# A change to a kernel

A Trainium2 kernel in Tile. Each change is traced through the code before it is run; then its result is given, and at the end why.

## The inputs

From the reference program:

~~~python
D_MODEL = 1024
BATCH = 1
SEQ = 512
DEPTH = 1
HEAD_DIM = 64
FOX_HEADS = 8
FOX_WIDTH = FOX_HEADS * HEAD_DIM
DIFF_HEADS = 4
DIFF_QK_WIDTH = DIFF_HEADS * 2 * HEAD_DIM
DIFF_V_DIM = 2 * HEAD_DIM
DIFF_V_WIDTH = DIFF_HEADS * DIFF_V_DIM
IN_WIDTH = 3 * FOX_WIDTH + FOX_HEADS + 2 * DIFF_QK_WIDTH + DIFF_V_WIDTH + 2 * D_MODEL
MEM_LEN = 256
CROSS_HEADS = 4
CROSS_WIDTH = CROSS_HEADS * HEAD_DIM
N_GROUPS = 4
EXPERTS_PER_GROUP = 8
N_EXPERTS = N_GROUPS * EXPERTS_PER_GROUP
TOP_K = 2
D_FF_EXPERT = 512
MOE_BLOCK = 256
Q_BLOCK = 128
ROPE_THETA = 10000.0
NORM_EPS = 1e-6
SUBLN_EPS = 1e-5
FGATE_BIAS_INIT = 3.0
kernel_name = 'hybrid_fox_diffattn_hmoe_block'
~~~

The reference program's inputs, by name, type and shape:

~~~text
x: float32 [1, 512, 1024]
mem: float32 [1, 256, 1024]
positions: int32 [1, 512]
g_mix: float32 [1, 1024]
w_in: float32 [1, 1024, 5128]
b_fgate: float32 [1, 8]
w_branch_a: float32 [1, 512, 1024]
w_branch_b: float32 [1, 512, 1024]
w_out: float32 [1, 1024, 1024]
lambda_q1: float32 [1, 64]
lambda_k1: float32 [1, 64]
lambda_q2: float32 [1, 64]
lambda_k2: float32 [1, 64]
g_diff_sub: float32 [1, 128]
g_cross: float32 [1, 1024]
g_mem: float32 [1, 1024]
w_cq: float32 [1, 1024, 256]
w_ckv: float32 [1, 1024, 512]
w_co: float32 [1, 256, 1024]
g_ffn: float32 [1, 1024]
w_group: float32 [1, 1024, 4]
b_group: float32 [1, 4]
w_expert: float32 [1, 1024, 32]
b_expert: float32 [1, 32]
w_exp_gate: float32 [1, 32, 1024, 512]
w_exp_up: float32 [1, 32, 1024, 512]
w_exp_down: float32 [1, 32, 512, 1024]
g_final: float32 [1024]
~~~

## The kernel

This version passes the check below. Parts that the changes do not touch are left out, as marked.

~~~python
import math
from contextlib import ExitStack
from fractions import Fraction
import concourse.bass as bass
import concourse.tile as tile
from concourse import mybir
from concourse.bass import ds
from concourse._compat import with_exitstack
F32 = mybir.dt.float32
F32R = mybir.dt.float32r
BF = mybir.dt.bfloat16
I32 = mybir.dt.int32
AF = mybir.ActivationFunctionType
OP = mybir.AluOpType
AX = mybir.AxisListType
P = 128
D = 1024
S = 512
NT = S // P
# ... lines 20 to 22 left out
CAP = 64
# ... lines 24 to 40 left out
):
    nc = tc.nc
    V, A, PE, G = nc.vector, nc.scalar, nc.tensor, nc.gpsimd
    cp = ctx.enter_context(tc.tile_pool(name="cp", bufs=1))
    pgp = ctx.enter_context(tc.tile_pool(name="pgp", bufs=NPG))
    ps = ctx.enter_context(tc.tile_pool(name="ps", bufs=1, space=bass.MemoryType.PSUM))
# ... lines 47 to 51 left out
    def page(shape, dt, name):
        return pgp.tile(list(shape), dt, name=name, tag="pg")
    bufs = {"w": 7, "pt": 5, "xn": 3, "tiny": 32, "ld": NLD}
# ... lines 55 to 62 left out
    def bank(name, tag):
        return ps.tile([P, 512], F32, name=name, tag=tag, bufs={"a": 2, "s": 4, "y": 2}[tag])
# ... lines 65 to 67 left out
    X = [page([P, 2, D], F32, f"x{i}") for i in range(2)]
# ... lines 69 to 86 left out
    XT = [page([P, 2, KD, P], F32, f"xT{i}") for i in range(2)]
# ... lines 88 to 92 left out
    class Stream:
# ... lines 94 to 101 left out
        def load(self, upto):
            while self.loaded < min(upto, 2 * len(self.spec), self.done + self.ahead.get(self.loaded // 2, NLD)):
# ... lines 104 to 106 left out
                if i in self.land:
                    if j == 0:
                        self.land[i] = page([P, k, n], F32, f"wr{i}")
# ... lines 110 to 117 left out
        def split(self, upto):
            while self.done < min(upto, 2 * len(self.spec)):
                i, j = divmod(self.done, 2)
                self.load(self.done + 1)
                _, k, n = self.spec[i]
                if j == 0:
                    self.hl[i] = [self.new.get((i, u), page)([P, k, n], F32R, f"w{u}{i}") for u in "hl"]
# ... lines 125 to 142 left out
        V.tensor_tensor(lo, src, hi.bitcast(F32), op=OP.subtract)
# ... lines 144 to 174 left out
    V.tensor_scalar(identf, jp, 0.0, None, op0=OP.is_equal)
# ... lines 176 to 179 left out
    onesb = c2.tile([P, P], BF, name="onesb")
# ... lines 181 to 200 left out
        V.scalar_tensor_tensor(t, yf, v, yf, op0=OP.mult, op1=OP.mult)
        V.tensor_scalar(t, t, -0.5, 1.5, op0=OP.mult, op1=OP.add)
        y2 = tiny([P, 1], f"{name}_z") if y2 is None else y2
        V.tensor_tensor(y2, yf, t, op=OP.mult)
        return y2
    def rms_stat(src, name, pool=False, out=None):
        junk = work([P, D], BF, name + "_j")
        ss = tiny([P, 1], name + "_ss")
        A.activation(junk, src, AF.Square, accum_out=ss)
        ln = tiny([P, 1], name + "_ln")
        A.activation(ln, ss, AF.Ln, scale=1.0 / D, bias=epsd)
        r0 = tiny([P, 1], name + "_r0")
        A.activation(r0, ln, AF.Exp, scale=-0.5)
        v = tiny([P, 1], name + "_v")
        if not pool:
            V.tensor_scalar(v, ss, 1.0 / D, 1e-6, op0=OP.mult, op1=OP.add)
            return newton(r0, v, name, out)
        G.tensor_scalar(v, ss, 1.0 / D, 1e-6, op0=OP.mult, op1=OP.add)
        t, y = tiny([P, 1], name + "_t"), tiny([P, 1], name + "_z")
        G.tensor_tensor(t, r0, v, op=OP.mult)
        G.tensor_tensor(t, t, r0, op=OP.mult)
        G.tensor_scalar(t, t, -0.5, 1.5, op0=OP.mult, op1=OP.add)
        G.tensor_tensor(y, r0, t, op=OP.mult)
        return y
    def t4(dst, src, n=4):
        for j in range(n):
            PE.transpose(dst[:, j * P:(j + 1) * P], src[:, j * P:(j + 1) * P], identf)
    def mm3(o, lh, ll, rh, rl, first, last):
        PE.matmul(o, lh, rh, start=first, stop=False)
        PE.matmul(o, lh, rl, start=False, stop=False)
        PE.matmul(o, ll, rh, start=False, stop=last)
# ... lines 232 to 234 left out
    HH = [page([P, 4, S], F32R, f"hh{q}") for q in range(2)]
    HL = [page([P, 4, S], F32R, f"hl{q}") for q in range(2)]
    def hk(H, k, sl=slice(0, S)):
        return H[k // 4][:, k % 4, sl]
    fv = page([P, NT, 512], F32, "fv")
# ... lines 240 to 264 left out
    def h_stat():
        ss, ln, r0, v, w = (tiny([P, NT], f"nx_{n}") for n in "slrvw")
        for t in range(NT):
            junk = work([P, D], BF, f"nx{t}_j")
            if t < NT - 1:
                A.activation(junk, xt(t), AF.Square, accum_out=ss[:, t:t + 1])
            else:
                V.tensor_tensor_reduce(junk, xt(t), xt(t), 1.0, 0.0, OP.mult, OP.add, ss[:, t:t + 1])
        A.activation(ln, ss, AF.Ln, scale=1.0 / D, bias=epsd)
        A.activation(r0, ln, AF.Exp, scale=-0.5)
        V.tensor_scalar(v, ss, 1.0 / D, 1e-6, op0=OP.mult, op1=OP.add)
        V.tensor_tensor(w, r0, v, op=OP.mult)
        V.tensor_tensor(w, w, r0, op=OP.mult)
        V.tensor_scalar(w, w, -0.5, 1.5, op0=OP.mult, op1=OP.add)
        V.tensor_tensor(rT, r0, w, op=OP.mult)
    warm = bank("warm", "a")
    for i in range(14):
        PE.matmul(warm[:, 0:P], identf, identf, start=True, stop=True)
# ... lines 283 to 308 left out
    for k in range(KD):
        PE.matmul(pz[0:16, :], lg[:, k, :], hk(HH, k), start=(k == 0), stop=False)
        PE.matmul(pz[0:16, :], lg[:, k, :], hk(HL, k), start=False, stop=(k == KD - 1))
    pR = bank("pR", "y")
    for t in range(NT):
        PE.matmul(pR[:, t * P:(t + 1) * P], rT[:, t:t + 1].to_broadcast([P, P]), identf, start=True, stop=True)
# ... lines 315 to 320 left out
    def fox_unit(c, w, j):
        if c not in fqk:
            fqk[c] = [page([P, 2, 2, S], F32R, f"fqk{c}{u}") for u in "hl"]
# ... lines 324 to 333 left out
    for t in range(NT):
        PE.transpose(pzt[:, t * 16:t * 16 + 16], zT[:, t * P:(t + 1) * P], identf[0:16, 0:16])
# ... lines 336 to 348 left out
    V.scalar_tensor_tensor(logf, zf, 0.0, lna, op0=OP.min, op1=OP.subtract)
    trif = c1.tile([P, P], F32, name="trif")
    V.tensor_scalar(trif, jp, 0.0, None, op0=OP.is_ge)
    identb = c1.tile([P, P], BF, name="identb")
    V.tensor_scalar(identb, jp, 0.0, None, op0=OP.is_equal)
    maskb = c1.tile([P, P], BF, name="maskb")
    V.tensor_scalar(maskb, jp, 0.0, NEG, op0=OP.is_gt, op1=OP.mult)
    ltb = c2.tile([P, P], BF, name="ltb")
    V.tensor_scalar(ltb, jp, 0.0, None, op0=OP.is_ge)
# ... lines 358 to 364 left out
    V.tensor_tensor(sel8, jm, jm2, op=OP.add)
# ... lines 366 to 368 left out
    for u in range(NT):
        PE.matmul(pc[:, 8 * u:32], onesf if u else trif, logf[:, 0:NT - u].rearrange("p t c -> p (t c)"),
# ... lines 371 to 376 left out
    for t in range(NT):
        PE.transpose(pct[0:8, t * P:(t + 1) * P], cq[:, t, :], identf)
# ... lines 379 to 389 left out
    def rotary_angles():
        G.tensor_scalar(gcc, gcc, 0.125, None, op0=OP.mult)
        G.tensor_tensor(wr, wr, gfc[:, :, None].to_broadcast([P, KD, 36]), op=OP.mult)
        rot["sc"] = page([P, 16, P], F32, "rt")
# ... lines 394 to 459 left out
        V.scalar_tensor_tensor(lam, es[0], LAM0, es[1], op0=OP.add, op1=OP.subtract)
    YAH = page([P, 4, S], F32R, "yah")
    YAL = page([P, 4, S], F32R, "yal")
    def qk_mm(banks, rows, d, j, q0, n):
        for u, w in ((0, 0), (0, 1), (1, 0)):
            for o, r0 in zip(banks, rows):
                r = slice(r0, r0 + 64)
                PE.matmul(o[:, 0:n], d[u][r, 0, j, q0:q0 + P], d[w][r, 1, j, 0:n], start=(u + w == 0), stop=False)
    class Fox:
# ... lines 469 to 471 left out
        def prep(self):
            st = Fox.state[self.pr] = {"cb": big(f"cb{self.pr}", (P, 2, S))}
            for i in range(2):
                o = bank(f"cbp{self.pr}{i}", "s")
                h = 2 * self.pr + i
                PE.matmul(o, sel8[:, h:h + 1].to_broadcast([64, P]), cT, start=True, stop=True)
                A.activation(st["cb"][:, i, :], o, AF.Copy)
        def scores(self):
# ... lines 480 to 483 left out
            for i in range(2):
                PE.matmul(self.banks[i][:, b * P:n], identb, maskb, start=False, stop=True)
        def soft(self):
            pr, b, n = self.pr, self.b, self.n
            st = Fox.state[pr]
            self.p = [work([P, S], F32, f"S{pr}{b}{i}") for i in range(2)]
            mx = tiny([P, 2], f"mx{pr}{b}")
            for i in range(2):
                V.tensor_tensor_reduce(self.p[i][:, 0:n], self.banks[i][:, 0:n], st["cb"][:, i, 0:n], 1.0, -3.0e38,
# ... lines 493 to 502 left out
        def combine(self):
            ri = tiny([P, 2], f"ri{self.pr}{self.b}")
            V.reciprocal(ri, self.ls)
            for i in range(2):
                p = self.p[i][:, 0:self.n]
                V.tensor_scalar(p, p, ri[:, i:i + 1], None, op0=OP.mult)
# ... lines 509 to 518 left out
        def av(self):
            pr, b = self.pr, self.b
            st = Fox.state[pr]
            if b == 0:
                st["y"] = bank(f"yo{pr}", "y")
            for j in range(b + 1):
                for i in range(2):
                    h = 2 * pr + i
                    PE.matmul(st["y"][64 * i:64 * i + 64, b * P:(b + 1) * P], fv[:, j, h * 64:h * 64 + 64],
                              self.pt[i][:, j * P:(j + 1) * P], start=(b + j == 0), stop=(j == b),
                              skip_group_check=True)
            if b == NT - 1:
                return lambda: lambda: split(YAH[:, pr, :], YAL[:, pr, :], st["y"])
# ... lines 532 to 539 left out
    def rope_unit(g, w, j):
        if g not in dqk:
            dqk[g] = [page([P, 2, 2, S], F32R, f"dqk{g}{u}") for u in "hl"]
        h, l = (t[:, w, j] for t in dqk[g])
        nm = f"r{g}{w}{j}"
        def evac(j, o):
# ... lines 546 to 548 left out
            def rest():
                sw = bank(nm + "s", "a")
                PE.matmul(sw, swp, h, start=True, stop=False)
                PE.matmul(sw, swp, l, start=False, stop=True)
# ... lines 553 to 559 left out
    class Diff:
# ... lines 561 to 563 left out
        def scores(self):
# ... lines 565 to 569 left out
            for i in range(4):
                PE.matmul(self.banks[i][:, b * P:n], identb, maskb, start=False, stop=True)
# ... lines 572 to 585 left out
        def combine(self):
            g, b, n = self.g, self.b, self.n
            ri = tiny([P, 4], f"dr{g}{b}")
            V.reciprocal(ri, self.ls)
            rl = tiny([P, 4], f"dm{g}{b}")
            V.tensor_scalar(rl, ri, lam, None, op0=OP.mult)
            for u in range(2):
                p1, p2 = self.p[2 * u], self.p[2 * u + 1]
                V.tensor_scalar(p2[:, 0:n], p2[:, 0:n], rl[:, 2 * u + 1:2 * u + 2], None, op0=OP.mult)
                V.scalar_tensor_tensor(p1[:, 0:n], p1[:, 0:n], ri[:, 2 * u:2 * u + 1], p2[:, 0:n],
                                       op0=OP.mult, op1=OP.subtract)
# ... lines 597 to 606 left out
        def av(self):
# ... lines 608 to 611 left out
            for u in range(2):
                h = 2 * g + u
                for j in range(b + 1):
                    PE.matmul(yo[:, b % 2, u], self.pt[u][:, j * P:(j + 1) * P], dv[:, j, h * P:(h + 1) * P],
# ... lines 616 to 630 left out
        def finish(self):
            g, b = self.g, self.b
            pt = bank(f"tz{g}{b}", "a")
            for u in range(2):
                for hh in range(2):
                    PE.transpose(pt[:, (2 * hh + u) * P:(2 * hh + u + 1) * P], self.yn[:, 2 * u + hh, :], identf)
# ... lines 637 to 645 left out
    def mem_load():
        M["x"] = page([P, 2, D], F32, "mt")
        nc.sync.dma_start(M["x"], mem[0].rearrange("(t p) d -> p t d", p=P))
        M["g"] = gvec(g_mem, "gb_mem")
    def mem_stat():
        ss = tiny([P, 2], "nm_ss")
        for t in range(2):
            junk = work([P, D], BF, f"nm{t}_j")
            A.activation(junk, M["x"][:, t], AF.Square, accum_out=ss[:, t:t + 1])
# ... lines 655 to 658 left out
    def mem_trans(t):
        if t == 0:
            M["h"] = page([P, KD, MEM], F32R, "mth")
            M["l"] = page([P, KD, MEM], F32R, "mtl")
# ... lines 663 to 670 left out
    def kv_unit(i, j):
        if "k" not in M:
            M["k"] = page([P, 4, MEM], F32R, "kch")
# ... lines 674 to 700 left out
    def gate_unit(br_, c, j):
        key = (br_, c // 2)
        if key not in GT:
            GT[key] = page([P, 4, S], F32, f"g{br_}{c // 2}")
# ... lines 705 to 710 left out
    def branch_unit(br_, c, j):
# ... lines 712 to 716 left out
        def evac(between=None):
# ... lines 718 to 721 left out
            if not MH:
                for i in range(2):
                    MH[i] = page([P, KD, S // 2], F32R, f"mh{i}")
                    ML[i] = page([P, KD, S // 2], F32R, f"ml{i}")
# ... lines 726 to 781 left out
    its = [Fox(pr, b) for pr in range(4) for b in range(NT)] + [Diff(g, b) for g in range(2) for b in range(NT)]
# ... lines 783 to 787 left out
    prev = fin = done = rows = None
    W.lazy = True
    Fox(0, 0).prep()
    for n, it in enumerate(its):
# ... lines 792 to 799 left out
        fin2 = prev.av() if prev is not None else None
# ... lines 801 to 808 left out
        if n == 7:
            dv = page([P, NT, 512], F32, "dv")
        it.combine()
# ... lines 812 to 832 left out
        if n == 15:
            YB["h"] = page([P, 4, S], F32R, "ybh")
            YB["l"] = page([P, 4, S], F32R, "ybl")
        done, prev, fin = prev, it, fin2
# ... lines 837 to 840 left out
    fin2 = prev.av()
# ... lines 842 to 845 left out
    prev.scale()
# ... lines 847 to 849 left out
    while units:
# ... lines 851 to 856 left out
        if n == 4:
            X = [page([P, 2, D], F32, f"xr{i}") for i in range(2)]
# ... lines 859 to 865 left out
    bufs = {"w": 1, "tiny": 32, "q": 2, "qt": 1, "y": 2, "hT": 2, "R": NT}
# ... lines 867 to 869 left out
    def out_unit(t, c, *more):
# ... lines 871 to 876 left out
        for u in (t, *more):
            if more:
                out_part(o[u], u, wh, wl, KD - 1)
            xs = xt(u)[:, 256 * c:256 * c + 256]
            V.tensor_tensor(xs, o[u], xs, op=OP.add)
# ... lines 882 to 906 left out
    def cross_scores(t):
        CX["s", t] = banks = [bank(f"cs{t}{i}", "s") for i in range(2)]
        q, k = CX["qt", t], M["k"]
        for m in range(2):
            for u, w in ((0, 0), (0, 1), (1, 0)):
                for i in range(2):
                    r = slice(64 * i, 64 * i + 64)
                    PE.matmul(banks[i][:, m * MEM:(m + 1) * MEM], q[r, u, m], k[r, 2 * w + m], start=(m + u + w == 0),
# ... lines 915 to 942 left out
    def cross_av(t):
        yo = bank(f"cy{t}", "y")
        for m in range(2):
            for j in range(2):
                for i in range(2):
                    h = 2 * m + i
                    PE.matmul(yo[64 * i:64 * i + 64, m * P:m * P + P], M["v"][:, j, h * 64:h * 64 + 64],
# ... lines 950 to 953 left out
    def cross_out(t):
        wh, wl = W.hl[c_co]
        y = CX["yT", t]
        for c in range(2):
# ... lines 958 to 960 left out
            xs = xt(t)[:, sl]
            V.tensor_tensor(xs, o, xs, op=OP.add)
    L = cp.tile([P, NT, 36], F32, name="L")
    def ffn_split(t):
        if t % 2 == 0:
            for u in "hl":
                CX[u, t // 2] = page([P, 2, D], F32R, f"hn{u}{t // 2}")
# ... lines 968 to 970 left out
        V.scalar_tensor_tensor(l, xt(t), r, h.bitcast(F32), op0=OP.mult, op1=OP.subtract)
# ... lines 972 to 979 left out
    def router(t):
        hT = CX["hT", t]
        o = bank(f"lg{t}", "yyaa"[t])
        for k in range(KD):
            PE.matmul(o[0:36, 0:P], wr[:, k], hT[:, k], start=(k == 0), stop=(k == KD - 1))
# ... lines 985 to 987 left out
    def router_t(t):
        o = bank(f"lgt{t}", "yyaa"[t])
        PE.transpose(o[:, 0:36], CX["lT", t], identf[0:36, 0:36])
        V.scalar_tensor_tensor(L[:, t], o[:, 0:36], CX["nf", t], br, op0=OP.mult, op1=OP.add)
    def iota(shape, pattern, base, mult, name, pool=cp):
# ... lines 993 to 1003 left out
    identr = cp.tile([NE, NE], BF, name="identr")
    G.tensor_copy(identr, identf[0:NE, 0:NE])
    Mb = cp.tile([P, NT, NE], BF, name="Mb")
# ... lines 1007 to 1022 left out
        def compare(out, v, k, op, by=None):
# ... lines 1024 to 1047 left out
    def ranks(t):
        if t == 0:
            CX["pr"] = bank("pr", "y")
        for u in range(t + 1):
            PE.matmul(CX["pr"][:, t * NE:(t + 1) * NE], ltb if u == t else onesb, Mb[:, u], start=(t == 0),
# ... lines 1053 to 1059 left out
    def gather(q, kb, t, o, first):
        for u in "hl":
            PE.matmul(o, CX[u, t // 2][:, t % 2, kb * P:(kb + 1) * P], GQ[q][:, t].rearrange("p e s -> p (e s)"),
# ... lines 1063 to 1117 left out
    for step in """T0 N0 U20 Q0 U21 K0 T1 N1 U30 U22 W Q1 S0 M0 K1 U23 U31 N2 T2 S1 P0 Q2 M1 U32 A0 U33 K2 T3 O0 N3 S2
        M2 Q3 P1 X0 K3 F0 A1 S3 M3 P2 R0 O1 L0 P3 F1 z0.0 A2 X1 z0.1 z0.2 z0.3 z0.4
        z0.5 A3 z0.6 z0.7 z0.8 O2 z0.9 z0.10 z0.11 E E E E R1 z0.12 z0.13 H0 X2 F2 L1 r0 O3 o0 z1.0 z1.1 H1 z1.2 z1.3
# ... lines 1121 to 1126 left out
        elif f == "E":
            EX.load(page)
# ... lines 1129 to 1141 left out
    for n in range(len(EX.pool), RING):
        EX.load(page2 if 10 <= n < 10 + NPG2 else page)
    pr = CX["pr"]
    for u in range(NT):
        PE.matmul(pr[:, NT * NE:NT * NE + NE], onesb, Mb[:, u], start=False, stop=(u == NT - 1),
# ... lines 1147 to 1162 left out
        V.tensor_reduce(gw, ge, axis=AX.X, op=OP.add)
# ... lines 1164 to 1166 left out
        V.scalar_tensor_tensor(gw, ex, 1.0, gw, op0=OP.add, op1=OP.mult)
        V.reciprocal(gw, gw)
        V.tensor_tensor(ex, gw, ex, op=OP.mult)
# ... lines 1170 to 1172 left out
        V.tensor_tensor(ws[0], ws[0], ws[1], op=OP.add)
        split(whl[:, :, :, 0], whl[:, :, :, 1], ws[0])
    WS = {}
    mA = mt([P, 5, 256], "A", F32, 1)
    def gather_out(q, kb, o):
        if kb == 0:
            XG[q] = page([P, KD, QUAD * CAP], F32, "xg")
# ... lines 1180 to 1196 left out
        V.tensor_tensor(off, a, n, op=OP.subtract)
# ... lines 1198 to 1202 left out
        V.tensor_tensor(b, off, a, op=OP.subtract)
# ... lines 1204 to 1212 left out
        V.tensor_tensor(rk, rk, zz, op=OP.add)
        V.tensor_tensor(n, n, b, op=OP.add)
# ... lines 1215 to 1227 left out
    def run_gather(r, kb):
# ... lines 1229 to 1232 left out
        for t in range(NT):
            for u in "hl":
                PE.matmul(o, CX[u, t // 2][:, t % 2, kb * P:(kb + 1) * P], CX["G", r][:, t, 0:n],
                          start=(t == 0 and u == "h"), stop=(t == NT - 1 and u == "l"))
        A.activation(CG[0][:, kb, 0:n], o, AF.Copy, scale=gfc[:, kb:kb + 1])
    def windows(p):
        q, qi = divmod(p, 2)
        XG[q] = XG[0]
        for a in range(2):
# ... lines 1242 to 1244 left out
            s0 = (2 * qi + a) * CAP
            A.activation(XG[0][:, :, s0:s0 + CAP], CG[0][:, :, ds(w, CAP)], AF.Copy)
    def slot_weights(q):
        o = bank("ws", "s")
        for i in range(2):
            for t in range(NT):
                PE.matmul(o[:, 4 * i:4 * i + 4], GQ[q][:, t, 2 * i:2 * i + 2].rearrange("p e s -> p (e s)"),
# ... lines 1252 to 1258 left out
    def gate_up(gu, xg, w, i):
        for j in range(2):
            for f in range(2):
                PE.matmul(gu[64 * f:64 * f + 64, :], xg(2 * i + j), w[:, :, j, 256 * f:256 * f + 256],
# ... lines 1263 to 1275 left out
    def down(hT, w, f, y, js=(0, 1)):
        for j in js:
            for a in range(len(hT)):
                PE.matmul(y[j][64 * a:64 * a + 64, :], hT[a][:, f % 2, f // 2], w(a, f)[:, j, f % 2],
                          start=(f == 0), stop=(f == 3))
    def down_out(y, ws, rows, y2=None, js=(0, 1)):
        y2 = y2 or mt([P, 2, 2, FF], "Y", F32R, 1)
        yh, yl = y2[:, 0], y2[:, 1]
        for j in js:
            A.activation(yh[rows, j], y[j][rows], AF.Copy, scale=ws)
            V.scalar_tensor_tensor(yl[rows, j], y[j][rows], ws, yh[rows, j].bitcast(F32), op0=OP.mult, op1=OP.subtract)
        return yh[rows], yl[rows]
    at = xt
    def combine(y, oh, t):
        banks = [bank(f"cb{j}", "s") for j in range(2)]
        for u in range(2):
            for j in range(2):
                PE.matmul(banks[j], oh[:, t * P:(t + 1) * P], y[u][:, j], start=(u == 0), stop=(u == 1))
        for j in range(2):
            sl = slice(512 * j, 512 * j + 512)
            xs = at(t)[:, sl]
            V.tensor_tensor(xs, banks[j], xs, op=OP.add)
    rkT = mA[0:NE, 3].bitcast(BF)
    def slots_t(p):
        o = bank("oh", "s")
        for a in range(2):
            PE.matmul(o[64 * a:64 * a + 64, :], identr[:, 2 * p + a:2 * p + a + 1].to_broadcast([NE, CAP]), rkT,
                      start=True, stop=True)
        oh = mt([P, S], "ohT", F32R, 1)
        V.tensor_scalar(oh, o, slot_p, None, op0=OP.is_equal)
        return oh
    def ranks_t():
        prt = bank("prt", "y")
        for t in range(NT):
            PE.transpose(prt[0:NE, t * P:(t + 1) * P], rk[:, t], identf)
        A.activation(rkT, prt[0:NE, :], AF.Copy)
    def overflow():
        spare = NPG2 - sum(EX.pool[n] is page2 for n in range(6 * NE - 4, 6 * NE))
        mreg = nc.values_load(cnti[0:1, NE:NE + 1], min_val=0, max_val=2 * S)
        with tc.If(mreg > CAP):
            with tc.For_i(0, NE, 1) as e:
                ce = nc.values_load(cnti[0:1, ds(e, 1)], min_val=0, max_val=2 * S)
                with tc.If(ce > CAP):
                    pages = [EX.fetch(page2 if i < spare else page, e, i) for i in range(6)]
                    sa = page([P, 1024], F32, "sa")
                    so = page([P, 1024], F32R, "oho")
                    oh = so[0:CAP, 256:768]
                    yo = page([P, 2, 2, FF], F32R, "yo")
                    sb = sa[:, 0:16]
                    rke, wse = sb[:, 0:NT], sb[0:CAP, 4:5]
                    V.tensor_copy(rke, rk[:, :, ds(e, 1)].rearrange("p t o -> p (t o)"))
                    wte = so[:, 768:776].rearrange("p (t u) -> p t u", u=2)
                    V.tensor_copy(wte, whl[:, :, ds(e, 1)].rearrange("p t o u -> p t (o u)"))
                    with tc.For_i(1, 2 * S // CAP, 1) as c:
                        with tc.If(ce > c * CAP):
                            V.tensor_scalar(rke, rke, -float(CAP), None, op0=OP.add)
                            g = so[:, 0:256].rearrange("p (t s) -> p t s", t=NT)
                            V.tensor_tensor(g, rke[:, :, None].to_broadcast([P, NT, CAP]),
                                            slot_f[:, None, :].to_broadcast([P, NT, CAP]), op=OP.is_equal)
                            xg = sa[:, 256:768].rearrange("p (k s) -> p k s", k=KD)
                            for kb in range(KD):
                                o = bank("gao", "s")[:, 0:CAP]
                                for t in range(NT):
                                    for u in "hl":
                                        PE.matmul(o, CX[u, t // 2][:, t % 2, kb * P:(kb + 1) * P], g[:, t],
                                                  start=(t == 0 and u == "h"), stop=(t == NT - 1 and u == "l"))
                                V.tensor_scalar(xg[:, kb], o, gfc[:, kb:kb + 1], None, op0=OP.mult)
                            ow = bank("wso", "s")
                            for t in range(NT):
                                PE.matmul(ow[0:CAP, 0:2], g[:, t], wte[:, t], start=(t == 0), stop=(t == NT - 1))
                            V.tensor_reduce(wse, ow[0:CAP, 0:2], axis=AX.X, op=OP.add)
                            po = bank("poh", "s")
                            for t in range(NT):
                                PE.transpose(po[0:CAP, t * P:(t + 1) * P], g[:, t].bitcast(F32), identf)
                            V.tensor_copy(oh, po[0:CAP, :])
                            gu = bank("guo", "a")
                            for i in range(4):
                                gate_up(gu, lambda k: xg[:, k], pages[i], i)
                            hT = [hidden_t(silu_mul(gu, sa[:, 768:1024], sa[:, 768:1024]), slot4(sa[:, 256:512]))]
                            y = [bank(f"ydo{j}", "a") for j in range(2)]
                            for f in range(4):
                                down(hT, lambda a, f: pages[4 + f // 2], f, y)
                            y = down_out(y, wse, slice(0, CAP), yo)
# ... lines 1359 to 1364 stand in the diff
    def first_rows(i):
        if i == 0:
            gather0(NT - 1, 0)
        if i < 3:
            gather0(NT - 1, i + 1)
        for i in [0, 1] if i == 0 else [i + 1] if i < 3 else []:
            for j in range(2):
                gather_out(0, 2 * i + j, CX["g0"][i][:, 256 * j:256 * j + 256])
    places()
    prev, ahead = None, 0
    for p in range(NE // 2):
        q, qi = divmod(p, 2)
        more = q + 1 < NE // QUAD
        final = not more and qi == 1
        h = []
        for a in range(2):
            e = 2 * p + a
            sl = slice((2 * qi + a) * CAP, (2 * qi + a + 1) * CAP)
            gu = bank(f"gu{e}", "a")
            for i in range(4):
                if e == 0:
                    first_rows(i)
# ... lines 1387 to 1393 stand in the diff
            if a == 0 and p in (1, 5, 9):
                for t in range(NT):
                    run_onehot((1, 5, 9).index(p), t)
                    if p == 1:
                        onehot(1, t)
            if a == 0 and more and qi == 0 and p > 0:
                for t in range(NT):
                    onehot(q + 1, t)
            if a == 0 and p == NE // 2 - 2:
                gfin = gq.tile([P, D], F32, name="gfin", tag="G")
                nc.sync.dma_start(gfin, bcast(g_final, D))
        hT = [hidden_t(h[0], slot4(mA[:, 1]))]
        if p == 0:
            slot_weights(0)
            ranks_t()
# ... lines 1409 to 1416 stand in the diff
                hT.append(hidden_t(h[1], slot4(mA[:, 2])))
        if late:
            slot_weights(q + 1)
        if 1 <= p < NE // 2 - 1 and run is None:
            windows(p + 1)
        oh = slots_t(p)
        y = [bank(f"yd{j}", "y") for j in range(2)]
        if final:
            break
        for f in range(4):
            down(hT, lambda a, f: EX.pages[2 * p + a, 4 + f // 2], f, y)
            if f % 2 == 1:
                EX.used(12 * p + 8 + f // 2 * 2, 12 * p + 9 + f // 2 * 2)
        prev = (down_out(y, WS[p], slice(0, P)), oh)
        ahead = 0
        if run is not None:
            for kb in range(KD):
                run_gather(run, kb)
            windows(p + 1)
            for ahead in range(2):
# ... lines 1437 to 1443 stand in the diff
        for f in fs:
            down(hT, lambda a, f: EX.pages[2 * p + a, 4 + f // 2], f, y, (j,))
    def rows(o, t, j, first):
        for u in range(2):
            PE.matmul(o, oh[:, t * P:(t + 1) * P], y2[:, u, j], start=first and u == 0, stop=(u == 1))
    def half_sum(t):
        b = bank(f"cl{t}", "sass"[t])
        rows(b, t, 0, True)
        xs = at(t)[:, 0:512]
        V.tensor_tensor(xs, b, xs, op=OP.add)
    def half_stat(t):
        xs = at(t)[:, 0:512]
        A.activation(junk, xs, AF.Square, accum_out=st[:, 0, t:t + 1])
    def half_gain(t):
        xs = at(t)[:, 0:512]
# ... lines 1459 to 1475 stand in the diff
        V.tensor_tensor(r, r0, w, op=OP.mult)
    def norm(t):
        r = st[:, 7, t:t + 1]
        xo = page([P, D], F32, "xo")
        A.activation(xo[:, 0:512], at(t)[:, 0:512], AF.Copy, scale=r)
        V.scalar_tensor_tensor(xo[:, 512:], xb[t], r, gfin[:, 512:], op0=OP.mult, op1=OP.mult)
        for sl in (slice(0, 512), slice(512, D)):
            nc.sync.dma_start(ov[:, t, sl], xo[:, sl])
    down_half(0)
    down_out(y, WS[p], slice(0, P), y2, (0,))
    down_half(1, (0, 1))
    overflow()
    A.preload_act_table_set("natural_log_exp_and_others")
# ... lines 1489 to 1521 stand in the diff
    0.10000000149011612, 0.0749894231557846, 0.05623413249850273, 0.04216964915394783,
    0.03162277489900589, 0.023713737726211548, 0.017782794311642647, 0.013335213996469975,
    0.009999999776482582, 0.007498942315578461, 0.005623413249850273, 0.0042169648222625256,
    0.003162277629598975, 0.0023713738191872835, 0.0017782794311642647, 0.0013335214462131262,
    0.0010000000474974513, 0.0007498941849917173, 0.000562341301701963, 0.0004216965171508491,
    0.0003162277571391314, 0.00023713737027719617, 0.00017782794020604342, 0.0001333521504420787,
)
_INS = ['x', 'mem', 'w_branch_a', 'w_branch_b', 'w_out', 'g_mem', 'w_cq', 'w_ckv', 'w_co', 'x_t', 'w_inp', 'small_g', 'small_a', 'small_b', 'small_c', 'g_final',
        'w_gu', 'w_dn']
_OUTS = [((1, 512, 1024), 'float32')]
def kernel(**inputs):
    import numpy as _np
    import concourse.bacc as _bacc
    import concourse.tile as _tile
    from concourse import mybir as _mybir
    from concourse.bass_utils import run_bass_kernel_spmd as _run
    nc = _bacc.Bacc("TRN2", target_bir_lowering=False, num_devices=1, dynamic_dma_scratch_size=1024)
    arrays, args = {}, []
    given = {n: _np.asarray(a) for n, a in inputs.items()}
    given["x_t"] = given["x"][0].reshape(NT, P, KD, P).transpose(0, 3, 2, 1).reshape(NT, P, KD * P)
    w = given["w_in"][0]
    w2 = _np.concatenate([w[:, :1536], w[:, 1544:]], axis=1)
    given["w_inp"] = w2.reshape(KD, P, 20, 256).transpose(2, 1, 0, 3).reshape(20, P, KD * 256)
    def cols(v):
        return v.reshape(-1, P).T
    def rows(v):
        return _np.broadcast_to(v.reshape(1, -1), (P, v.size))
    def tiles(v):
        return v.reshape(KD, P, -1).transpose(1, 0, 2).reshape(P, -1)
    pos = cols(given["positions"].reshape(-1).astype(_np.int32)).copy().view(_np.float32)
    small = [_np.zeros((P, 8), _np.float32), cols(given["g_cross"]), rows(given["b_fgate"]),
             rows(_np.array(_INV_FREQ, dtype=_np.float32))]
    small += [rows(given[n]) for n in ("lambda_q1", "lambda_k1", "lambda_q2", "lambda_k2")]
    small += [tiles(w[:, 1536:1544]), cols(given["g_diff_sub"]), pos, _np.zeros((P, 28), _np.float32)]
    given["small_g"] = cols(given["g_mix"])
    given["small_a"] = _np.concatenate(small, axis=1)
    given["small_b"] = _np.concatenate([tiles(_np.concatenate([given["w_group"][0], given["w_expert"][0]], axis=1)),
                                        rows(given["b_group"]), rows(given["b_expert"])], axis=1)
    given["small_c"] = cols(given["g_ffn"])
    gate, up, down = (_np.asarray(inputs[n])[0] for n in ("w_exp_gate", "w_exp_up", "w_exp_down"))
    gu = _np.stack([w.reshape(NE, 4, 2, P, FF) for w in (gate, up)], axis=2)
    given["w_gu"] = gu.transpose(0, 1, 4, 2, 3, 5).reshape(NE, 4, P, 4 * FF)
    given["w_dn"] = down.reshape(NE, 2, 2, P, 2, FF).transpose(0, 1, 3, 4, 2, 5).reshape(NE, 2, P, 4 * FF)
    for name in _INS:
        a = _np.ascontiguousarray(given[name])
        arrays[f"in_{name}_dram"] = a
        args.append(nc.dram_tensor(f"in_{name}_dram", a.shape, _mybir.dt.from_np(a.dtype), kind="ExternalInput").ap())
    for i, (shape, dtype) in enumerate(_OUTS):
        dt = _mybir.dt.from_np(_np.dtype(dtype))
        args.append(nc.dram_tensor(f"out_{i}_dram", shape, dt, kind="ExternalOutput").ap())
    with _tile.TileContext(nc) as tc:
        tile_hybrid_block(tc, *args)
    r = _run(nc, [arrays], core_ids=[0])
    got = tuple(r.results[0][f"out_{i}_dram"] for i in range(len(_OUTS)))
    return got[0]
~~~

## The check

Each version is built for the chip and then run in the instruction-level simulator with its race detector on. The run must end, and the outputs must be finite and agree with the reference within bounds. A version can fail by a data race, a semaphore race, a deadlock, NaN or inf, wrong values, a read of memory that it has not written, or a refusal by the build. The simulator fills memory that was never written with NaN and refuses most reads of bytes that still belong to an earlier tile. Tile gives a tile its slot at its first write; tiles of one tag take their slots in the order in which the code first writes them, while other ready work may be reordered; a deadlock over slots is found when the kernel is built.

## Change 1, to the kernel above

~~~diff
--- before.py
+++ after.py
@@ -1359,6 +1359,15 @@
                             for t in range(NT):
                                 combine(y, oh, t)
     xb = {}
+    def keep(y, oh, t):
+        xb[t] = bank(f"xb{t}", "s")
+        o = bank(f"cb{t}", "s")
+        for u in range(2):
+            PE.matmul(xb[t], oh[:, t * P:(t + 1) * P], y[u][:, 1], start=(u == 0), stop=False)
+        for u in range(2):
+            PE.matmul(o, oh[:, t * P:(t + 1) * P], y[u][:, 0], start=(u == 0), stop=(u == 1))
+        xs = at(t)[:, 0:512]
+        V.tensor_tensor(xs, o, xs, op=OP.add)
     def x_bank(t):
         xb[t] = b = bank(f"xb{t}", "assy"[t])
         PE.matmul(b, identf, at(t)[:, 512:], start=True, stop=False)
@@ -1387,7 +1396,9 @@
                 gate_up(gu, lambda k: XG[q][:, k, sl], EX.pages[e, i], i)
                 EX.used(12 * p + 4 * a + i)
                 if final and a == 0 and i >= 2:
-                    combine(*prev, i - 2)
+                    keep(*prev, i - 2)
+                if final and a == 1 and i == 0:
+                    combine(*prev, 2)
             if e == 0:
                 weights()
             h.append(silu_mul(gu, mA[:, 4 * a], mA[:, 4 * a]))
@@ -1409,8 +1420,8 @@
         late = more and qi == 1
         run = {i // 2 - 1: r for r, (i, _) in enumerate(RUNS)}.get(p)
         for t in range(NT):
-            if final and t < 2:
-                combine(*prev, 2 + t)
+            if final and t == 0:
+                combine(*prev, 3)
             elif prev is not None and not final and ahead + t < NT:
                 combine(*prev, ahead + t)
             if t == 1:
@@ -1437,7 +1448,7 @@
                 combine(*prev, ahead)
             ahead = 2
     ov = out[0].rearrange("(t p) d -> p t d", p=P)
-    junk = page([P, 512], BF, "junk")
+    junk, junk2 = (page([P, 512], BF, f"junk{i}") for i in range(2))
     st = mt([P, 8, NT], "st", bufs=1)
     y2 = mt([P, 2, 2, FF], "Y", F32R, 1)
     def down_half(j, fs=range(4)):
@@ -1459,17 +1470,18 @@
         V.tensor_tensor(xs, xs, gfin[:, 0:512], op=OP.mult)
     def last(t):
         rows(xb[t], t, 1, False)
+    def last_sum(t):
+        xs = at(t)[:, 512:]
+        V.tensor_tensor(xs, xb[t], xs, op=OP.add)
+        xb[t] = xs
+    def last_stat(t):
         A.activation(junk, xb[t], AF.Square, accum_out=st[:, 1, t:t + 1])
-    def mean(t):
-        s0, s1, q, v = (st[:, i, t:t + 2] for i in range(4))
+    def factor():
+        s0, s1, q, v, ln, r0, w, r = (st[:, i] for i in range(8))
         V.tensor_scalar(q, s0, 1.0 / D, 1e-6, op0=OP.mult, op1=OP.add)
         V.scalar_tensor_tensor(v, s1, 1.0 / D, q, op0=OP.mult, op1=OP.add)
-    def root(t):
-        v, ln, r0 = (st[:, i, t:t + 2] for i in range(3, 6))
         A.activation(ln, v, AF.Ln)
         A.activation(r0, ln, AF.Exp, scale=-0.5)
-    def factor(t):
-        v, _, r0, w, r = (st[:, i, t:t + 2] for i in range(3, 8))
         V.tensor_tensor(w, r0, v, op=OP.mult)
         V.tensor_tensor(w, w, r0, op=OP.mult)
         V.tensor_scalar(w, w, -0.5, 1.5, op0=OP.mult, op1=OP.add)
@@ -1489,33 +1501,29 @@
     for t in range(2):
         half_sum(t)
         half_stat(t)
-    x_bank(0)
     down_half(1, (2, 3))
     half_gain(0)
     half_gain(1)
     down_out(y, WS[p], slice(0, P), y2, (1,))
-    for t in range(2, NT):
-        half_sum(t)
-        half_stat(t)
-    x_bank(1)
-    last(0)
-    half_gain(2)
-    last(1)
+    half_sum(2)
+    half_sum(3)
+    half_stat(2)
     x_bank(2)
-    mean(0)
-    last(2)
-    root(0)
+    for t in (2, 0, 1):
+        last(t)
     x_bank(3)
     last(3)
+    last_stat(2)
+    for t in range(2):
+        last_sum(t)
+        last_stat(t)
+    V.tensor_tensor_reduce(junk2, at(3)[:, 0:512], at(3)[:, 0:512], 1.0, 0.0, OP.mult, OP.add, st[:, 0, 3:4])
+    half_gain(2)
     half_gain(3)
-    factor(0)
-    norm(0)
-    mean(2)
-    root(2)
-    norm(1)
-    factor(2)
-    norm(2)
-    norm(3)
+    last_stat(3)
+    factor()
+    for t in range(NT):
+        norm(t)
 _INV_FREQ = (
     1.0, 0.7498942017555237, 0.5623413324356079, 0.4216965138912201,
     0.3162277638912201, 0.23713737726211548, 0.17782793939113617, 0.1333521455526352,
~~~

### Trace

**1. Hunks in order.**
- `keep` is new. It allocates `xb{t}` and `cb{t}` (tag "s", 4 banks) and issues four matmuls and one add into `at(t)[:, 0:512]`.
- Last pair: `combine(*prev, i - 2)` becomes `keep(*prev, i - 2)`, and `combine(*prev, 2)` runs at a=1, i=0.
- The t loop: only `combine(*prev, 3)` remains, at t=0.
- `junk` gains a partner `junk2` (tag "pg").
- `last` loses its activation. `last_sum` and `last_stat` are new. `mean`, `root` and `factor(t)` merge into `factor()` over all of `st`.
- Tail: `x_bank(0)` and `x_bank(1)` go, sums and statistics are reordered, and one `tensor_tensor_reduce` is added.

**2. Is every contribution of `prev` still added once?** At p=15, a=0, i=2 and 3 give `keep` t=0 and t=1. Each puts half 0 in `cb{t}` and adds it to x columns 0:512. Half 1 goes into `xb[t]`, unadded. At a=1, i=0 comes t=2 and at loop t=0 comes t=3, both halves each. For t=1..3 of the loop the `if` fails and `not final` blocks the `elif`. All four row tiles are covered once. `down_out` returns `yh[rows], yl[rows]`, so `y[u][:, 1]` is [128, 512] F32R, the same operand `combine` takes at j=1. `oh` slices are [128, 128] F32R.

**3. Are `prev`'s buffers still intact?** `ohT` and `Y` have one buffer each. The next `ohT` is written in `slots_t(15)`, after the t loop, so after `combine(*prev, 3)`. The next `Y` is written by `down_out(..., y2, (0,))`, later still. All added readers come before these in code, and Tile releases a slot only after all accessors.

**4. Half 1 of rows 0 and 1.** `xb[t]` starts with u=0 `start=True`, then u=1 accumulates. Later `last(t)` calls `rows(xb[t], t, 1, False)`: start is False for both, stop at u=1. The sum is prev plus last pair. `last_sum` then does `xs = xb + xs` on `at(t)[:, 512:]`, which brings in the residual and all earlier experts. Does overflow's work survive? Its `combine` adds to SBUF columns 512: before `last_sum` reads them. Previously `x_bank(0)` after overflow carried it; now `last_sum`, also after it, does. Correct.

**5. Can another matmul clear the open group's bits?** The Trainium skill's PSUM page says `first_mm` clears the whole 2 KiB bank on the quadrants written. `bank` allocates [128, 512] F32, exactly 2048 bytes per partition, so each live tile owns its bank. `cb{t}`, gate_up's "a" bank and overflow's banks are different ones while `xb[t]` lives. An open group already spans overflow: `down_half(1, (0, 1))` before and `(2, 3)` after use `y[1]`. No clearing occurs.

**6. Do four "s" banks suffice?** After `keep(0)`: xb0 held, cb0 released by its add. After `keep(1)`: xb0 and xb1 held, two free.
- `combine` 2 needs two together, then frees them; `combine` 3 likewise.
- `slots_t` needs one, freed by the is_equal.
- Overflow: "gao" eight times, one at a time; "wso", then "poh"; `combine` two together. Two free banks serve each, since earlier ones have readers that do not wait on xb0 or xb1.
- Tail: cl0, then cl2 and cl3, each freed by an add; then xb2 takes one. Peak is three held plus nothing pending, since cl2 and cl3 precede x_bank(2).

The body of `hidden_t` is left out, so its bank tag is not seen; nothing printed puts it over two. Slot reuse is from a free set rather than a strict ring.

**7. "y" and "a" banks.** yd0 is freed by `down_out` half 0, so `x_bank(3)` on "y" can follow. Tag "a" now carries only cl1 in the tail instead of also xb0. Overflow's "guo", "ydo0", "ydo1" keep their old situation, because `x_bank(0)` was after them.

**8. Pages.** `junk` is first written by `half_stat(0)`, after `overflow()`; `junk2` by the new reduce, later. Overflow needs `sa`, `so` and `yo` in "pg" beyond its six weight pages, and these are released by then; the four CX pages have overflow as their last reader too. Two junk and four xo pages make six, against at least seven released. A slot arrives at first write, so the extra name holds nothing during overflow.

**9. Statistics.** `st[:, 0, 0:3]` comes from `half_stat(0..2)`, column 3 from the reduce: at(3) squared, scale 1.0, initial 0.0, add. The argument form equals that of `h_stat`. `half_gain(2)` and `half_gain(3)` are written after both squares of unscaled data, and the write-after-read is tracked. `st[:, 1]` gets columns 2, 0, 1, 3 from `last_stat`. For t=0 and 1 `xb[t]` is by then the SBUF sum; for 2 and 3 it is PSUM, begun by `x_bank` after `combine` and overflow. Order for t=2: x_bank(2), last(2), last_stat(2). No column is missing.

**10. `factor()`.** Eight names from `range(8)` on [P, 8, NT]: s0, s1, q, v, ln, r0, w, r at rows 0..7, matching the old rows (v 3, ln 4, r0 5, w 6, r 7). `norm` reads row 7. Every read row is written inside or by step 9. No call to `mean` or `root` remains, and `factor` is called without arguments.

**11. Operand legality.** `last_sum` has one PSUM input and one SBUF input. In `norm`, t=0 and 1 now read SBUF for both tensors, all from partition 0, so no differing quadrants. The reduce reads and writes SBUF only. `last_stat` on ScalarE reads PSUM or SBUF, both permitted. Each xb bank is used by PE, then VectorE or ScalarE; Tile orders same-bank accesses of two engines. For xb2 and xb3 ScalarE reads, then VectorE reads in `norm`, as before.

**12. Queue cycles.** PE order: cl2, cl3, x_bank(2), last 2, 0, 1, x_bank(3), last 3. x_bank(2) waits for an add of cl2 or cl3, whose matmuls are earlier on PE. VectorE's last_sum waits for `last(0)`, which waits only for y2 and its own bank. No edge runs back.

**13. Weighing.** No fault was found. The riskiest new access is the partial sum in xb0 and xb1 held across overflow; it is closed by whole-bank tiles, two remaining "s" banks and `last_sum` after overflow. The unseen `hidden_t` leaves a small doubt on bank supply. The forecast is a pass.

Verdict before the run: it passes the check (chance of passing: 88 in 100).

### Result

The version deadlocked.

~~~text
DeadlockException: Deadlock detected!
Tile gao_7941 (needed by I-7871, BassTileConditionalBlock from kernel.py::1315) is waiting for a slot of tag 's' of pool 'ps' (bufs=4); only 2 of that tag's slots are held (by xb0_7767, xb1_7778), but this control-flow block can't start until as many are free as its body uses.
If the tiles on a line above must be live at the same time, raise bufs= for their tag or give some of them another tag.
  line 1580, in kernel: with _tile.TileContext(nc) as tc:
~~~

## Trying a fix

The block of `overflow()` starts only when as many slots of tag 's' (bufs=4) are free as its body uses. `xb0_7767` and `xb1_7778` hold 2, leaving 2; `gao_7941` cannot start. The change's `xb[t] = bank(f"xb{t}", "s")` in `keep` sets it off: those groups close only in `last(0)` and `last(1)`, after the block, so the wait is circular. The body's printed 's' tiles are eight `gao`, `wso`, `poh` and four `cb0`, `cb1` pairs; step 6 counted only those live together. A repair must cut the body's 's' use to two. Tag "y" cannot spare two banks, as `yd1` stays open across the block. Tag "a" is free there and already serves `guo`, `ydo0` and `ydo1`, so the printed 's' tiles go there.

~~~diff
--- before.py
+++ after.py
@@ -1287,6 +1287,6 @@
         return yh[rows], yl[rows]
     at = xt
-    def combine(y, oh, t):
-        banks = [bank(f"cb{j}", "s") for j in range(2)]
+    def combine(y, oh, t, tag="s"):
+        banks = [bank(f"cb{j}", tag) for j in range(2)]
         for u in range(2):
             for j in range(2):
@@ -1335,5 +1335,5 @@
                             xg = sa[:, 256:768].rearrange("p (k s) -> p k s", k=KD)
                             for kb in range(KD):
-                                o = bank("gao", "s")[:, 0:CAP]
+                                o = bank("gao", "a")[:, 0:CAP]
                                 for t in range(NT):
                                     for u in "hl":
@@ -1341,9 +1341,9 @@
                                                   start=(t == 0 and u == "h"), stop=(t == NT - 1 and u == "l"))
                                 V.tensor_scalar(xg[:, kb], o, gfc[:, kb:kb + 1], None, op0=OP.mult)
-                            ow = bank("wso", "s")
+                            ow = bank("wso", "a")
                             for t in range(NT):
                                 PE.matmul(ow[0:CAP, 0:2], g[:, t], wte[:, t], start=(t == 0), stop=(t == NT - 1))
                             V.tensor_reduce(wse, ow[0:CAP, 0:2], axis=AX.X, op=OP.add)
-                            po = bank("poh", "s")
+                            po = bank("poh", "a")
                             for t in range(NT):
                                 PE.transpose(po[0:CAP, t * P:(t + 1) * P], g[:, t].bitcast(F32), identf)
@@ -1358,5 +1358,5 @@
                             y = down_out(y, wse, slice(0, CAP), yo)
                             for t in range(NT):
-                                combine(y, oh, t)
+                                combine(y, oh, t, "a")
     xb = {}
     def keep(y, oh, t):
~~~

No printed line of the block then takes an 's' bank, so `xb0` and `xb1` can stay. On "a" at most two tiles are live together: `ydo0` with `ydo1`, then `cb0` with `cb1`, each freed by earlier reads; the block already needed that tag. The left-out `hidden_t` likely takes one 's' bank, for which two remain; more than two would deadlock again. Faults in the tail that the build hid are the other risk, so a pass is likely. Chance of passing: 83 in 100.

The patched version passed the check.

The run confirms that with the block's printed 's' tiles on "a" the build completes and the values agree; the patched version was not run on a chip. The patch cures the fault and keeps the change whole. The block's printed banks now share two slots, so no more than two of them can be live at once. "A repair must cut the body's 's' use" is too strong: ending `xb0` and `xb1` before `overflow()` would also do. That `hidden_t` takes one 's' bank was a guess; the pass shows only that what the block's left-out calls take of that tag fits beside `xb0` and `xb1`.

## Why change 1 failed

The message gives the rule: a conditional block starts once as many slots of a tag are free as its body uses, so a tile held from before it and last read after it lowers the supply for the whole block. Before the change no printed 's' bank lived across `overflow()`: `x_bank(0)` and `x_bank(1)` came after it, and of the printed banks only `yd1` spanned it, under a tag that no printed line of the body takes.

On a chip. The build stops while the instructions are being ordered, so no program exists and nothing reaches a chip.

The trace in hindsight. Step 6 went wrong: "Two free banks serve each, since earlier ones have readers that do not wait on xb0 or xb1". It assumed that slots are handed out tile by tile inside the block as they free. The block is scheduled as one unit, and the slots that its body uses have to be free on entry. That need is a number of slots, at most the tag's own, however many tiles the body has: the patched body has more than two printed tiles on "a", a tag of two slots, and it builds. That number was the point to question.

Step 5 is right that the `y[1]` group already spans overflow and that no bits are cleared, but this is no precedent for slots: that bank has tag "y", which the printed body does not use. Step 13 repeated the error of step 6 when it counted "two remaining "s" banks" as closing the risk. Step 12 walked only tail instructions and claimed "No edge runs back". The edges through the block, from slot release to entry and from its write of `at(t)` to `last_sum`, were not drawn there.

Step 6's tail peak of three is also low: `xb0`, `xb1`, `cl2` and `cl3` can be live together, which just fits four. The patched version leaves the tail as it was and passes.

To carry over. When a change keeps a tile live across a control-flow block that uses the same tag, compare the slots left with what the whole body needs on entry, not with its momentary peak. Then check whether the held tile's last reader comes after the block.
